# A change to a kernel

A Trainium2 kernel in Tile. Each change is traced through the code before it is run; then its result is given, and at the end why.

## The reference

~~~python
import jax, jax.numpy as jnp
from jax import lax
import numpy as np
D_MODEL = 1024
BATCH = 1
SEQ = 2048
DEPTH = 1
MIX_WIDTH = D_MODEL
HEAD_DIM = 64
ATTN_WIDTH = MIX_WIDTH // 2
ATTN_HEADS = ATTN_WIDTH // HEAD_DIM
SGU_WIDTH = MIX_WIDTH - ATTN_WIDTH
SGU_GROUP_DIM = 64
SGU_GROUPS = SGU_WIDTH // SGU_GROUP_DIM
SGU_CHUNK = 128
DILATED_PATTERNS = ((128, 1), (512, 4), (2048, 16))
BLOCK_Q = 128
ROPE_THETA = 500000.0
ROT_DIM = HEAD_DIM // 4
ROT_HALF = ROT_DIM // 2
D_FF = ((8 * D_MODEL // 3 + 255) // 256) * 256
IN_PROJ_WIDTH = 3 * ATTN_WIDTH + 2 * SGU_WIDTH
RMS_EPS = 1e-6
LN_EPS = 1e-5
kernel_name = "hymba_dilated_attn_gmlp_sandwich_block"
def rms_norm(x, gain):
    xf = x.astype(jnp.float32)
    y = xf * lax.rsqrt(jnp.mean(xf * xf, axis=-1, keepdims=True) + RMS_EPS)
    return (y * gain.astype(jnp.float32)).astype(x.dtype)
def layer_norm(x, gain, bias):
    xf = x.astype(jnp.float32)
    mu = jnp.mean(xf, axis=-1, keepdims=True)
    xc = xf - mu
    y = xc * lax.rsqrt(jnp.mean(xc * xc, axis=-1, keepdims=True) + LN_EPS)
    return (y * gain.astype(jnp.float32) + bias.astype(jnp.float32)).astype(x.dtype)
def partial_rotary(x, positions):
    inv_freq = ROPE_THETA ** (-jnp.arange(0, ROT_DIM, 2, dtype=jnp.float32) / ROT_DIM)
    ang = positions.astype(jnp.float32)[:, :, None, None] * inv_freq
    cos, sin = jnp.cos(ang), jnp.sin(ang)
    xf = x.astype(jnp.float32)
    x1 = xf[..., :ROT_HALF]
    x2 = xf[..., ROT_HALF:ROT_DIM]
    out = jnp.concatenate([x1 * cos - x2 * sin, x2 * cos + x1 * sin, xf[..., ROT_DIM:]], axis=-1)
    return out.astype(x.dtype)
def dilated_window_attention(q, k, v, window, dilation):
    B, H, S, Dh = q.shape
    L = S // dilation
    W = window // dilation
    nblk = -(-L // BLOCK_Q)
    Lp = nblk * BLOCK_Q
    def strided(t):
        return t.reshape(B, H, L, dilation, Dh).transpose(0, 1, 3, 2, 4)
    qs, ks, vs = strided(q), strided(k), strided(v)
    qs = jnp.pad(qs, ((0, 0), (0, 0), (0, 0), (0, Lp - L), (0, 0)))
    kv_pad = ((0, 0), (0, 0), (0, 0), (W, Lp - L), (0, 0))
    kp = jnp.pad(ks, kv_pad)
    vp = jnp.pad(vs, kv_pad)
    blk = jnp.arange(nblk)[:, None]
    col = jnp.arange(BLOCK_Q + W)[None, :]
    idx = blk * BLOCK_Q + col
    kb = kp[:, :, :, idx]
    vb = vp[:, :, :, idx]
    qb = qs.reshape(B, H, dilation, nblk, BLOCK_Q, Dh)
    scale = 1.0 / np.sqrt(HEAD_DIM)
    s = jnp.einsum('bhrnqd,bhrnkd->bhrnqk', qb, kb,
                   preferred_element_type=jnp.float32) * scale
    row = jnp.arange(BLOCK_Q)[:, None]
    dist = row + W - jnp.arange(BLOCK_Q + W)[None, :]
    key_pos = jnp.arange(nblk)[:, None, None] * BLOCK_Q + jnp.arange(BLOCK_Q + W)[None, None, :] - W
    mask = (dist >= 0)[None] & (dist <= W)[None] & (key_pos >= 0)
    s = jnp.where(mask, s, jnp.finfo(jnp.float32).min)
    m = jnp.max(s, axis=-1, keepdims=True)
    p = jnp.exp(s - m)
    denom = jnp.sum(p, axis=-1, keepdims=True)
    o = jnp.einsum('bhrnqk,bhrnkd->bhrnqd', p, vb.astype(jnp.float32)) / denom
    lse = (m + jnp.log(denom))[..., 0]
    o = o.reshape(B, H, dilation, Lp, Dh)[:, :, :, :L]
    lse = lse.reshape(B, H, dilation, Lp)[:, :, :, :L]
    o = o.transpose(0, 1, 3, 2, 4).reshape(B, H, S, Dh)
    lse = lse.transpose(0, 1, 3, 2).reshape(B, H, S)
    return o, lse
def dilated_mixture_attention(q, k, v):
    outs, lses = [], []
    for window, dilation in DILATED_PATTERNS:
        o, lse = dilated_window_attention(q, k, v, window, dilation)
        outs.append(o)
        lses.append(lse)
    wts = jax.nn.softmax(jnp.stack(lses, axis=0), axis=0)
    o = jnp.sum(wts[..., None] * jnp.stack(outs, axis=0), axis=0)
    return o.astype(q.dtype)
def spatial_gating(u, v, ln_gain, ln_bias, w_spatial, b_spatial):
    B, S, _ = u.shape
    u = jax.nn.gelu(u, approximate=False)
    v = layer_norm(jax.nn.gelu(v, approximate=False), ln_gain, ln_bias)
    vc = v.reshape(B, S // SGU_CHUNK, SGU_CHUNK, SGU_GROUPS, SGU_GROUP_DIM)
    causal = jnp.tril(jnp.ones((SGU_CHUNK, SGU_CHUNK), dtype=bool))
    w = jnp.where(causal[None], w_spatial, 0.0).astype(v.dtype)
    mixed = jnp.einsum('gij,bnjgc->bnigc', w, vc) + b_spatial.T[:, :, None].astype(v.dtype)
    return u * mixed.reshape(B, S, SGU_WIDTH)
def setup_inputs(seed: int = 0) -> dict:
    key = jax.random.key(seed)
    ks = jax.random.split(key, 20)
    f32 = jnp.float32
    def nrm(k, shape, scale):
        return jax.random.normal(k, shape, f32) * scale
    def gain(k, width):
        return 1.0 + 0.05 * jax.random.normal(k, (DEPTH, width), f32)
    x = jax.random.normal(ks[0], (BATCH, SEQ, D_MODEL), f32)
    offsets = jax.random.randint(ks[1], (BATCH, 1), 0, 4096, dtype=jnp.int32)
    positions = (jnp.arange(SEQ, dtype=jnp.int32)[None, :] + offsets).astype(jnp.int32)
    return {
        "x": x,
        "positions": positions,
        "pre_mix_norm": gain(ks[2], D_MODEL),
        "w_in": nrm(ks[3], (DEPTH, D_MODEL, IN_PROJ_WIDTH), D_MODEL ** -0.5),
        "sgu_ln_gain": gain(ks[4], SGU_WIDTH),
        "sgu_ln_bias": nrm(ks[5], (DEPTH, SGU_WIDTH), 0.02),
        "sgu_w_spatial": nrm(ks[6], (DEPTH, SGU_GROUPS, SGU_CHUNK, SGU_CHUNK), 0.5 * SGU_CHUNK ** -0.5),
        "sgu_b_spatial": 1.0 + nrm(ks[7], (DEPTH, SGU_GROUPS, SGU_CHUNK), 0.1),
        "attn_out_norm": gain(ks[8], ATTN_WIDTH),
        "sgu_out_norm": gain(ks[9], SGU_WIDTH),
        "w_out": nrm(ks[10], (DEPTH, MIX_WIDTH, D_MODEL), MIX_WIDTH ** -0.5),
        "post_mix_norm": gain(ks[11], D_MODEL),
        "pre_ffn_norm": gain(ks[12], D_MODEL),
        "w_gate": nrm(ks[13], (DEPTH, D_MODEL, D_FF), D_MODEL ** -0.5),
        "w_up": nrm(ks[14], (DEPTH, D_MODEL, D_FF), D_MODEL ** -0.5),
        "w_down": nrm(ks[15], (DEPTH, D_FF, D_MODEL), D_FF ** -0.5),
        "post_ffn_norm": gain(ks[16], D_MODEL),
    }
def reference(x, positions, pre_mix_norm, w_in, sgu_ln_gain, sgu_ln_bias, sgu_w_spatial,
              sgu_b_spatial, attn_out_norm, sgu_out_norm, w_out, post_mix_norm,
              pre_ffn_norm, w_gate, w_up, w_down, post_ffn_norm):
    B, S, _ = x.shape
    for l in range(DEPTH):
        h = rms_norm(x, pre_mix_norm[l])
        proj = h @ w_in[l]
        q, k, v_a, u, v_s = jnp.split(
            proj, [ATTN_WIDTH, 2 * ATTN_WIDTH, 3 * ATTN_WIDTH, 3 * ATTN_WIDTH + SGU_WIDTH], axis=-1)
        q = partial_rotary(q.reshape(B, S, ATTN_HEADS, HEAD_DIM), positions).transpose(0, 2, 1, 3)
        k = partial_rotary(k.reshape(B, S, ATTN_HEADS, HEAD_DIM), positions).transpose(0, 2, 1, 3)
        v_a = v_a.reshape(B, S, ATTN_HEADS, HEAD_DIM).transpose(0, 2, 1, 3)
        attn = dilated_mixture_attention(q, k, v_a)
        attn = attn.transpose(0, 2, 1, 3).reshape(B, S, ATTN_WIDTH)
        sgu = spatial_gating(u, v_s, sgu_ln_gain[l], sgu_ln_bias[l],
                             sgu_w_spatial[l], sgu_b_spatial[l])
        mixed = jnp.concatenate([rms_norm(attn, attn_out_norm[l]),
                                 rms_norm(sgu, sgu_out_norm[l])], axis=-1)
        y = mixed @ w_out[l]
        x = x + rms_norm(y, post_mix_norm[l])
        h = rms_norm(x, pre_ffn_norm[l])
        f = (jax.nn.silu(h @ w_gate[l]) * (h @ w_up[l])) @ w_down[l]
        x = x + rms_norm(f, post_ffn_norm[l])
    return x
_drawn_inputs = setup_inputs
def setup_inputs(seed=0):
    import zlib
    import numpy as np
    out = dict(_drawn_inputs(seed))
    spreads = {}
    factors = {'sgu_ln_gain': 6.077, 'sgu_ln_bias': 32.533}
    for name, (base, spread) in spreads.items():
        noise = np.random.default_rng([zlib.crc32(name.encode()), seed]).standard_normal(out[name].shape)
        drawn = base * np.exp(spread * noise) if base else spread * noise
        out[name] = __import__('jax').numpy.asarray(drawn.astype(out[name].dtype))
    for name, factor in factors.items():
        out[name] = (out[name] * factor).astype(out[name].dtype)
    return out
~~~

## The kernel

This version passes the check below. Parts that the changes do not touch are left out, as marked.

~~~python
from contextlib import ExitStack
from itertools import islice
import numpy as np
import concourse.bass as bass
import concourse.tile as tile
from concourse import mybir
from concourse.masks import make_identity
F32 = mybir.dt.float32
F32R = mybir.dt.float32r
I32 = mybir.dt.int32
AF = mybir.ActivationFunctionType
ALU = mybir.AluOpType
PSUM = bass.MemoryType.PSUM
DRAM = bass.MemoryType.DRAM
P = 128
SEQ = 2048
DM = 1024
NM = 4
TB = 512
NH = 8
HD = 64
DFF = 2816
NFF = DFF // P
NG = NFF // 2
PROD = (1, 2, 5, 6, 3, 7, 4)
KT = DM // P
NEG = -1.0e30
RMS_EPS = 1e-6
# ... lines 29 to 32 left out
    for _ in range(n):
# ... lines 34 to 57 left out
W_RAW = 3
HP_W = 1000
HP_E = 1000
HP_Q = 200
HP_O = 100
HP_P = -20
WARM = 24
W_KEPT = 10
SU_AT = 1
XR = 1
# ... lines 68 to 82 stand in the diff
C_TRIL = 1152
C_FREQ = 1280
C_W = 1281
class Body:
    def __init__(self, tc, ctx, t):
        self.tc, self.nc, self.ctx, self.t = tc, tc.nc, ctx, t
        self.const = ctx.enter_context(tc.tile_pool(name="const", bufs=1))
        self.dram = ctx.enter_context(tc.tile_pool(name="scr", bufs=1, space=DRAM))
        self.early = ExitStack()
        self.psd = self.early.enter_context(tc.tile_pool(name="psd", bufs=4, space=PSUM))
        self.psq = self.early.enter_context(tc.tile_pool(name="psq", bufs=2, space=PSUM))
        self.psv = self.early.enter_context(tc.tile_pool(name="psv", bufs=2, space=PSUM))
        self.tiny = ctx.enter_context(tc.tile_pool(name="tiny", bufs=1))
        self.wp = self.early.enter_context(tc.tile_pool(name="wp", bufs=1))
        d = self.dram
        self.kT = [[d.tile([512, TB], F32, name=f"kT{m}_{s}") for s in range(2)] for m in range(NM)]
        self.qT = [[d.tile([512, TB], F32, name=f"qT{m}_{s}") for s in range(2)] for m in range(NM)]
        self.vD = [d.tile([NH, TB, P], F32, name=f"vD{m}") for m in range(NM)]
        self.wc = [[[d.tile([P, 512], F32, name=f"wc{c}_{k}_{s}") for s in range(2)] for k in range(KT)]
                   for c in range(5)]
        self.seen = [False] * 5
        self.h = [None] * NM
# ... lines 105 to 113 stand in the diff
        self.hD = d.tile([KT, 2, P, TB], F32, name="hD")
        self.rA = [d.tile([2 * TB], F32, name=f"rA{x}") for x in range(2)]
    def dma(self, out, in_):
        if out.dtype == F32R:
            out = out.bitcast(F32)
        if in_.dtype == F32R:
            in_ = in_.bitcast(F32)
        self.nc.sync.dma_start(out, in_)
    def rstd(self, ss, n, inv_n, eps, name, parts=P):
        v = self.nc.vector
        a = self.tiny.tile([parts, n], F32, name=name + "_a", tag="rs_a", bufs=2, padded_shape=[P, 32])
        y = self.tiny.tile([parts, n], F32, name=name + "_y", tag="rs_y", bufs=5, padded_shape=[P, 32])
        w = self.tiny.tile([parts, n], F32, name=name + "_w", tag="rs_w", bufs=2, padded_shape=[P, 32])
        v.tensor_scalar(a, ss, inv_n, eps, ALU.mult, ALU.add)
        v.tensor_scalar(y.bitcast(I32), a.bitcast(I32), 1, None, ALU.logical_shift_right)
        v.tensor_scalar(y.bitcast(I32), y.bitcast(I32), -1, 0x5F3759DF, ALU.mult, ALU.add)
        for _ in range(3):
            v.scalar_tensor_tensor(w, y, -0.5, y, ALU.mult, ALU.mult)
            v.tensor_tensor(w, w, a, ALU.mult)
            v.scalar_tensor_tensor(y, w, 1.5, y, ALU.add, ALU.mult)
        return y
    def wtile(self, src, perm=False, shape=None, save=None, pool=None, bufs=None):
        nc = self.nc
        pool, bufs = (pool, bufs) if pool else (self.wp, W_SPL)
        raw = self.wp.tile([P, 512], F32, name="w_raw", tag="w_raw", bufs=W_RAW)
        hi = pool.tile([P, 512], F32R, name="w_hi", tag="w_hi", bufs=bufs)
        lo = pool.tile([P, 512], F32R, name="w_lo", tag="w_lo", bufs=bufs)
        dst = raw if shape is None else raw.rearrange("p (a b) -> p a b", a=shape)
# ... lines 142 to 162 left out
    def group(self, nk, load, mms, evac, tail=2):
        nc = self.nc
        banks = [self.psd.tile([P, 512], F32, name="d", tag="d") for _ in range(4)]
        def emit(k, w, b):
            ops = mms(k, w, b)
            for j, (lhsT, rhs) in enumerate(ops):
                nc.tensor.matmul(banks[b], lhsT, rhs, start=(k == 0 and j == 0),
                                 stop=(k == nk - 1 and j == len(ops) - 1))
        for k in range(nk - tail):
            w = load(k)
            for b in range(4):
                emit(k, w, b)
            yield
        ws = [load(k) for k in range(nk - tail, nk)]
        for b in range(4):
            for k in range(nk - tail, nk):
                emit(k, ws[k - nk + tail], b)
            with self.tc.high_priority(HP_E):
                evac(b, banks[b])
            yield
# ... lines 183 to 188 left out
    def setup_gains(self):
        nc, t, c, pool = self.nc, self.t, self.const, self.su_pool
        self.gT = c.tile([P, 40], F32, name="gT")
# ... lines 192 to 196 left out
        ps = self.psq.tile([P, 512], F32, name="qk", tag="qk")
# ... lines 198 to 212 left out
        for scale, nparts in ((2048.0, 4), (1.0, 3)):
# ... lines 214 to 226 left out
        for src, dst in ((s, self.sinD), (c, self.cosD)):
# ... lines 228 to 236 left out
        for half in range(2):
# ... lines 238 to 247 left out
    def prep(self, src, pool, tag, gcol, hi, lo, r=None, first=False):
        nc = self.nc
        def load(n):
            xs[n] = pool.tile([P, 4, 512], F32, name="xs", tag=tag[0], bufs=tag[1])
            for j in range(4):
                self.dma(xs[n][:, j, :], src[j * P:(j + 1) * P, 512 * n:512 * n + 512])
                yield
        xs = [None, None]
        if r is None:
            ss = self.tiny.tile([P, 2, 4], F32, name="ss", tag="ss", bufs=4)
            if first:
                drain(load(0), load(1))
# ... lines 260 to 285 left out
    def stats(self, m, pool):
        nc = self.nc
        ss = self.tiny.tile([P, 2, 4], F32, name="ss", tag="ss", bufs=4)
        for n in range(2):
            for j in range(4):
                xr = pool.tile([P, 512], F32, name="xst", tag="xst", bufs=2)
# ... lines 292 to 296 left out
        self.r0[m] = self.tiny.tile([P, 4], F32, name="r0", tag="r0", bufs=2)
# ... lines 298 to 304 left out
    def ip_load2(self, c, pool):
# ... lines 306 to 308 left out
        def load(k):
            kept[k] = self.wtile(w_in[k, :, c * 512:(c + 1) * 512], perm=c < 2, pool=pool, bufs=W_KEPT)
            return kept[k]
# ... lines 312 to 319 left out
    def ip_start(self, m, pool, first=False):
        hh, hl = self.ip_tiles(m, pool)
        yield from self.prep(self.t["x"][0, m * TB:(m + 1) * TB], self.ip, ("big", 4), 0, hh, hl, self.r0[m], first)
# ... lines 323 to 327 left out
    def ip_again(self, m):
        h = self.ip_tiles(m, self.ip)
        for k in range(KT):
            for i in range(2):
                self.dma(h[i][k], self.hD[k, i])
            yield
# ... lines 334 to 339 left out
    def feat(self, m):
        hh, hl = self.h[m]
        def mms(k, w, b):
            s = slice(b * P, (b + 1) * P)
            return ((w[0][:, s], hh[k]), (w[0][:, s], hl[k]), (w[1][:, s], hh[k]))
        return mms
    def rotary(self, m, pool, tabs, n=1):
        rows = slice(m * TB, (m + 1) * TB)
        cs = pool.tile([P, TB], F32, name="cs", tag="cs", bufs=n)
        sn = pool.tile([P, TB], F32, name="sn", tag="sn", bufs=n)
        for half in range(2):
# ... lines 351 to 353 left out
    def ip_kq(self, m, sec, load, tabs):
        nc, pool, v = self.nc, self.ip, self.nc.vector
        scr = (self.qT, self.kT)[sec][m]
        def evac(b, ps):
            cs, sn = tabs[m]
            oh = pool.tile([P, TB], F32R, name="io", tag="io", bufs=4)
            ol = pool.tile([P, TB], F32R, name="io", tag="io", bufs=4)
            ohv, olv, src = self.s4(oh), self.s4(ol), self.i4(ps)
            if b == 0:
                u = pool.tile([P, TB], F32, name="rot", tag="io", bufs=4)
                w = pool.tile([P, TB], F32, name="rot", tag="io", bufs=4)
                v.scalar_tensor_tensor(u[0:64], ps[64:128], -1.0, sn[64:128], ALU.mult, ALU.mult)
                v.tensor_tensor(u[64:128], ps[0:64], sn[0:64], ALU.mult)
                v.tensor_tensor(w, ps, cs, ALU.mult)
                v.tensor_tensor(w, w, u, ALU.add)
                src = self.i4(w)
            nc.scalar.copy(ohv, src)
            v.tensor_tensor(olv, src, ohv.bitcast(F32), ALU.subtract)
            self.dma(scr[0][b * P:(b + 1) * P, :], oh)
            self.dma(scr[1][b * P:(b + 1) * P, :], ol)
        yield from self.group(KT, load, self.feat(m), evac)
    def ip_v(self, m, load):
        nc, pool, v = self.nc, self.ip, self.nc.vector
        def evac(b, ps):
            pv = ps.rearrange("p (h e d) -> p h e d", h=4, e=2)
            for e in range(2):
                vo = pool.tile([P, 4, 2, HD], F32R, name="io", tag="io", bufs=4)
                nc.scalar.copy(vo[:, :, e, :], pv[:, :, e, :])
                v.tensor_tensor(vo[:, :, 1 - e, :], pv[:, :, e, :], vo[:, :, e, :].bitcast(F32), ALU.subtract)
                self.dma(self.vD[m][e::2, b * P:(b + 1) * P, :].rearrange("h p d -> p h d"),
                         vo.rearrange("p h s d -> p h (s d)"))
        yield from self.group(KT, load, self.tok(m), evac)
    def ip_qkv(self, m):
        tabs = {}
        self.rotary(m, self.ip, tabs)
        yield from self.ip_kq(m, 1, self.ip_load(1), tabs)
        yield from self.ip_kq(m, 0, self.ip_load(0), tabs)
        yield from self.ip_v(m, self.ip_load(2))
    def ip_su(self, m):
# ... lines 393 to 421 left out
    def ip_gate(self, m):
# ... lines 423 to 425 left out
        ws = pool.tile([P, 2, 8, P], F32R, name="ws", tag="big", bufs=4)
        self.dma(ws, self.wsD)
        for _ in range(GATE_LAG):
# ... lines 429 to 450 left out
        for _ in range(GATE_LAG):
# ... lines 452 to 470 left out
    def stacks(self, x, h):
        nc, pool = self.nc, self.ap
        nkm = 2 * (x + 1)
        def rows(scr):
# ... lines 475 to 477 left out
        ks = [pool.tile([P, TB], F32R, name="ks", tag="ks", bufs=4) for _ in range(nkm)]
# ... lines 479 to 551 left out
    def scores(self, x, h, st):
        nc, v, pool = self.nc, self.nc.vector, self.ap
        ks, k1, nf, qs, ql = self.stacks(x, h)
# ... lines 555 to 563 left out
        for r in range(4):
            for pr in range(x + 1):
                us = []
                for m in (2 * pr, 2 * pr + 1) if pr < x else (2 * pr + 1, 2 * pr):
                    last = m == 2 * x + 1
# ... lines 569 to 631 left out
    def mix(self, x, h, st, pair):
# ... lines 633 to 644 left out
        if h % 2 == 0:
            pair["at"] = pool.tile([P, 1024], F32, name="at", tag="at", bufs=1)
            pair["un"] = pool.tile([P, 1024], F32, name="un2", tag="un2", bufs=1)
            pair["rb"] = pool.tile([P, 1024], F32, name="rb", tag="rb", bufs=1)
        at, un2, rb = pair["at"], pair["un"], pair["rb"]
        seen = set()
        cnt = 0
        for phase in range(2):
# ... lines 653 to 662 left out
            last = {b: len(outs) - 1 - outs[::-1].index(b) for b in (0, 1)}
            cnt = 0
            todo = []
# ... lines 666 to 733 left out
        self.to_row(red[0:32], dd, "dn")
        self.dma(rb[A], dd.partition_broadcast(64))
        if h % 2 == 1:
            for mm in range(2):
                c = slice(512 * mm, 512 * mm + 512)
                v.tensor_tensor(at[:, c], at[:, c], un2[:, c], ALU.add)
                t3 = at[:, c].rearrange("p (i r) -> p r i", r=4)
                v.tensor_tensor(t3, t3, rb.rearrange("p (r m i) -> p r m i", r=4, m=2)[:, :, mm, :], ALU.mult)
                self.dma(self.aT[2 * x + mm][h // 2], at[:, c])
            if h == 1:
                nc.scalar.activation(self.ssq[x], at, AF.Square)
            else:
                nc.scalar.activation(un2, at, AF.Square)
                v.tensor_tensor(self.ssq[x], self.ssq[x], un2, ALU.add)
        yield
    def attn_norm(self, x):
        red = self.lanes(self.ssq[x], ALU.add, "an")
# ... lines 751 to 757 stand in the diff
        grow = []
        for n in range(2):
# ... lines 760 to 766 stand in the diff
            if i < 8:
# ... lines 768 to 773 stand in the diff
                v.tensor_tensor(y[n][:, b, :], ps, grow[n], ALU.mult)
            yield from self.group(n_k, lambda k, n=n: load(k, n), ops, evac)
        for i in range(XR):
            fetch(i)
# ... lines 778 to 802 stand in the diff
                    self.dma(raw, self.aT[m][kt])
                    v.tensor_tensor(raw, raw, rb, ALU.mult)
                    g = self.gT[:, 8 + kt:9 + kt]
                    nc.scalar.activation(ah[kt], raw, AF.Copy, scale=g)
                    v.scalar_tensor_tensor(al[kt], raw, g, ah[kt].bitcast(F32), ALU.mult, ALU.subtract)
                else:
                    self.dma(raw, self.sT[m][kt - 4])
                    nc.scalar.copy(ah[kt], raw)
                    v.tensor_tensor(al[kt], raw, ah[kt].bitcast(F32), ALU.subtract)
        w_out = t["w_out"][0].rearrange("(k p) c -> k p c", p=P)
        def ops(k, w, b):
            s = slice(b * P, (b + 1) * P)
            k = order[k]
# ... lines 816 to 822 stand in the diff
        lo = self.fw.tile([P, 512], F32R, name="wl", tag="wl", bufs=F_SPL)
        hv, lv = hi, lo
        if len(src.shape) == 3:
            hv, lv = (t.rearrange("p (a b) -> p a b", a=src.shape[1]) for t in (hi, lo))
        with self.tc.high_priority(HP_W):
            nc.scalar.copy(hv, src)
            nc.vector.tensor_tensor(lv, src, hv.bitcast(F32), ALU.subtract)
        return hi, lo
    def gain_b(self, i, ps, slot, b=None):
        nc, v, q = self.nc, self.nc.vector, self.nc.gpsimd
        A, B, D, E = (slot(n) for n in range(4))
        with self.tc.high_priority(HP_E):
            if i == 1:
                nc.scalar.copy(A, ps)
            elif i == 2:
                v.tensor_tensor(E, ps, A, ALU.add)
            elif i == 5:
                nc.scalar.copy(B, ps)
            elif i in (6, 4):
                v.tensor_tensor(A, ps, A, ALU.add)
            elif i == 3:
                v.tensor_tensor(D, ps, A, ALU.add)
                q.tensor_tensor(D, D, B, ALU.add)
# ... lines 846 to 854 stand in the diff
        self.th = th
        def keep(i, kt, src):
            hi = self.hp.tile([P, TB], F32R, name="th", tag="th", bufs=28)
            lo = self.hp.tile([P, TB], F32R, name="tl", tag="tl", bufs=28)
# ... lines 859 to 878 stand in the diff
            keep(2, kt, b21)
            keep(3, kt, b22)
            yield
            q.tensor_tensor(b11, b12, b11, ALU.subtract)
            q.tensor_tensor(b12, b22, b12, ALU.subtract)
            q.tensor_tensor(b22, b22, b11, ALU.subtract)
            q.tensor_tensor(b21, b21, b22, ALU.subtract)
            keep(5, kt, b11)
            keep(7, kt, b12)
            yield
# ... lines 889 to 906 stand in the diff
                with self.tc.high_priority(HP_W):
                    q.tensor_tensor(s1, a21, a22, ALU.add)
                    q.tensor_tensor(s2, s1, a11, ALU.subtract)
                    q.tensor_tensor(s4, a12, s2, ALU.subtract)
                    q.tensor_tensor(s3, a11, a21, ALU.subtract)
                left = {1: a11, 2: a12, 3: s4, 4: a22, 5: s1, 6: s2, 7: s3}
                slots = [pool.tile([P, TB], F32, name="fs", tag="fs", bufs=F_OUT) for _ in range(4)]
                for i in PROD:
                    hi, lo = self.split(left[i])
                    ps = self.psf.tile([P, 512], F32, name="d", tag="d", bufs=6)
                    for k in range(4):
                        c = slice(k * P, k * P + P)
                        h, l = self.th[i][k]
                        for n, (a, b) in enumerate(((hi, h), (hi, l), (lo, h))):
                            nc.tensor.matmul(ps, a[:, c], b, start=(k == 0 and n == 0), stop=(k == 3 and n == 2))
# ... lines 922 to 927 stand in the diff
            a12, a22, a21, a11 = both[1]
            s1, s2, s4 = (pool.tile([P, TB], F32, name="fc", tag="fc", bufs=F_CMB) for _ in range(3))
            q.tensor_tensor(s1, a21, a22, ALU.add)
            q.tensor_tensor(s2, s1, a11, ALU.subtract)
# ... lines 932 to 951 stand in the diff
        grow = pool.tile([P, 2, 512], F32, name="gr", tag="gr", bufs=1)
        self.dma(grow.rearrange("p n c -> p (n c)"), t["post_ffn_norm"][0].partition_broadcast(P))
        ss = self.tiny.tile([P, 2, 2, 4], F32, name="ssf", tag="ssf", bufs=2)
        right = {1: lambda k: wd[2 * k, :, 0:512], 2: lambda k: wd[2 * k + 1, :, 0:512],
# ... lines 956 to 972 stand in the diff
        def evac(i, b, ps):
            self.gain_b(i, ps, lambda n: slots[n][:, b, :])
            if i not in done:
                return
# ... lines 977 to 984 stand in the diff
        def finish(blk):
            v.tensor_tensor(ss[:, blk, 0, :], ss[:, blk, 0, :], ss[:, blk, 1, :], ALU.add)
            r = self.rstd(ss[:, blk, 0, :], 4, 1.0 / DM, RMS_EPS, "po")
            rows(blk, range(4), lambda j: r[:, j:j + 1])
        for i in PROD:
            banks = [self.psf.tile([P, 512], F32, name="d", tag="d", bufs=6) for _ in range(4)]
            def mm(b, k, w):
                s = slice(b * P, (b + 1) * P)
                for n, (a, c) in enumerate(((w[0], w[2]), (w[0], w[3]), (w[1], w[2]))):
                    nc.tensor.matmul(banks[b], a[:, s], c, start=(k == 0 and n == 0), stop=(k == NG - 1 and n == 2))
            for k in range(NG - 2):
                w = load(i, k)
                for b in range(4):
                    mm(b, k, w)
                yield
            tail = [load(i, k) for k in (NG - 2, NG - 1)]
            for b in range(4):
                for n, w in enumerate(tail):
                    mm(b, NG - 2 + n, w)
                evac(i, b, banks[b])
# ... lines 1005 to 1012 stand in the diff
    live = {0: a, 1: b}
    while live:
        if 1 not in live or (0 in live and ia * nb <= ib * na):
            w = 0
        else:
            w = 1
        try:
            next(live[w])
        except StopIteration:
            del live[w]
        if w == 0:
            ia += 1
        else:
            ib += 1
        yield
def drain(*gens):
    for g in gens:
        for _ in g:
            pass
def chain(*gens):
    for g in gens:
        yield from g
# ... lines 1035 to 1037 left out
def merge(a, na, b, nb):
    drain(_merge(a, na, b, nb))
def build(tc, t):
    with ExitStack() as ctx:
        b = Body(tc, ctx, t)
        b.junk = b.const.tile([P, 512], mybir.dt.bfloat16, name="junk")
        ipx = ExitStack()
        ip = ipx.enter_context(tc.tile_pool(name="ip", bufs=1, side="left"))
        b.ip = ip
        with tc.tile_pool(name="sp", bufs=1, side="right") as sp:
            with tc.tile_pool(name="su", bufs=1) as su:
                b.setup(su)
                drain(b.ip_start(0, sp, True))
# ... lines 1051 to 1058 left out
                drain(_merge(g, 10 - SU_AT, chain(islice(p, 8), call(b.rotary, 0, sp, tabs, 2), p), 17))
            with tc.tile_pool(name="su2", bufs=1) as su:
                b.spatial(su)
            b.rotary(1, sp, tabs, 2)
            drain(_merge(chain(b.ip_kq(1, 1, w[1][1], tabs), *(b.ip_kq(m, 0, w[0][m], tabs) for m in range(2)),
                               *(b.ip_v(m, w[2][m]) for m in range(2))), 50, chain(b.ip_keep(0), b.stats(2, sp), b.stats(3, sp)),
                         36))
        atx = ExitStack()
        at = atx.enter_context(tc.tile_pool(name="at", bufs=1, side="right"))
# ... lines 1068 to 1071 left out
        def heads(x):
            st, pair = {}, {}
            yield from b.scores(x, 0, st)
            for h in range(NH):
                ahead = b.scores(x, h + 1, st) if h + 1 < NH else iter(())
                for step in b.mix(x, h, st, pair):
                    yield
                    if step:
                        next(ahead, None)
                        yield
# ... lines 1082 to 1126 stand in the diff
def kernel(**inputs):
    import concourse.bacc as _bacc
    from concourse.bass_utils import run_bass_kernel_spmd as _run
    nc = _bacc.Bacc("TRN2", target_bir_lowering=False, num_devices=1)
    arrays, args = {}, {}
    for name in _INS:
        a = np.ascontiguousarray(inputs[name])
        arrays[f"in_{name}"] = a
        args[name] = nc.dram_tensor(f"in_{name}", a.shape, mybir.dt.from_np(a.dtype), kind="ExternalInput").ap()
    c = shape_constants()
    arrays["consts"] = c
    args["consts"] = nc.dram_tensor("consts", c.shape, F32, kind="ExternalInput").ap()
    args["out"] = nc.dram_tensor("out", (1, SEQ, DM), F32, kind="ExternalOutput").ap()
# ... lines 1140 to 1143 left out
~~~

## The check

Each version is built for the chip and then run in the instruction-level simulator with its race detector on. The run must end, and the outputs must be finite and agree with the reference within bounds. A version can fail by a data race, a semaphore race, a deadlock, NaN or inf, wrong values, a read of memory that it has not written, or a refusal by the build. The simulator fills memory that was never written with NaN and refuses most reads of bytes that still belong to an earlier tile. Tile gives a tile its slot at its first write; tiles of one tag take their slots in the order in which the code first writes them, while other ready work may be reordered; a deadlock over slots is found when the kernel is built.

## Change 1, to the kernel above

~~~diff
--- before.py
+++ after.py
@@ -68,15 +68,15 @@
 PV_LAG = 1
 GATE_LAG = 1
 PV_BUF = 3
+R1 = 1.2
+R2 = 1.1
+W_SPL = 4
+ST_AT = 12
 F_SPL = 4
-F_RAW = 5
+F_RAW = 4
 F_SUM = 6
 F_OUT = 10
 F_CMB = 4
-H_SPLIT = 0.55
-R1 = 1.2
-R2 = 1.1
-W_SPL = 4
 C_S4A = 0
 C_S4B = 512
 C_P1 = 896
@@ -105,9 +105,10 @@
         self.su = {}
         self.r0 = [None] * NM
         self.r1 = [None] * NM
-        self.fS = [[[d.tile([P, TB], F32, name=f"fS{x}_{i}_{g}") for g in range(NG)] for i in range(8)]
-                   for x in range(2)]
+        self.fD = [d.tile([NFF, P, TB], F32, name=f"fD{m}") for m in range(2)]
+        self.fS = [[d.tile([P, TB], F32, name=f"fS{i}_{g}") for g in range(NG)] for i in range(8)]
         self.tS = [[d.tile([P, TB], F32, name=f"tS{i}_{g}") for g in range(NG)] for i in range(8)]
+        self.rR = [d.tile([TB], F32, name=f"rR{m}") for m in range(NM)]
         self.aT = [d.tile([4, P, TB], F32, name=f"aT{m}") for m in range(NM)]
         self.sT = [d.tile([4, P, TB], F32, name=f"sT{m}") for m in range(NM)]
         self.x1 = [d.tile([TB, DM], F32, name=f"x1_{m}") for m in range(NM)]
@@ -751,7 +752,10 @@
         r = self.rstd(red[0:32], 32, 1.0 / 512, RMS_EPS, "an", parts=32)
         self.to_row(r, self.rA[x], "an")
         yield
-    def out_rows(self, m, n_k, load, ops, res, gain, dst):
+    def ff_pools(self, pool, apool):
+        self.fp = pool
+        self.fa = apool
+    def out_rows(self, m, n_k, load, ops, res, gain, dst, keep):
         nc, v, pool = self.nc, self.nc.vector, self.fp
         y = [pool.tile([P, 4, 512], F32, name="y", tag="y", bufs=2) for _ in range(2)]
         ss = self.tiny.tile([P, 2, 4], F32, name="ssy", tag="ssy", bufs=3)
@@ -760,7 +764,8 @@
             g = pool.tile([P, 512], F32, name="grow", tag="grow", bufs=1)
             self.dma(g, self.t[gain][0, 512 * n:512 * n + 512].partition_broadcast(P))
             grow.append(g)
-        sk = self.tiny.tile([P, 2, 4], F32, name="ssk", tag="ssk", bufs=3)
+        if keep:
+            sk = self.tiny.tile([P, 2, 4], F32, name="ssk", tag="ssk", bufs=3)
         xs = {}
         todo = [(n, j) for n in range(2) for j in range(4)]
         def fetch(i):
@@ -768,6 +773,14 @@
                 n, j = todo[i]
                 xs[i] = pool.tile([P, 512], F32, name="xr", tag="xr", bufs=XR)
                 self.dma(xs[i], res[j * P:(j + 1) * P, 512 * n:512 * n + 512])
+        def row(i, r):
+            n, j = todo[i]
+            yj = y[n][:, j, :]
+            v.scalar_tensor_tensor(yj, yj, r, xs[i], ALU.mult, ALU.add)
+            self.dma(dst[j * P:(j + 1) * P, 512 * n:512 * n + 512], yj)
+            if keep:
+                nc.scalar.activation(self.junk, yj, AF.Square, accum_out=sk[:, n, j:j + 1])
+            fetch(i + XR)
         for n in range(2):
             def evac(b, ps, n=n):
                 nc.scalar.activation(self.junk, ps, AF.Square, accum_out=ss[:, n, b:b + 1])
@@ -778,25 +791,25 @@
         v.tensor_tensor(ss[:, 0, :], ss[:, 0, :], ss[:, 1, :], ALU.add)
         r = self.rstd(ss[:, 0, :], 4, 1.0 / DM, RMS_EPS, "po")
         for i, (n, j) in enumerate(todo):
-            yj = y[n][:, j, :]
-            v.scalar_tensor_tensor(yj, yj, r[:, j:j + 1], xs[i], ALU.mult, ALU.add)
-            self.dma(dst[j * P:(j + 1) * P, 512 * n:512 * n + 512], yj)
-            nc.scalar.activation(self.junk, yj, AF.Square, accum_out=sk[:, n, j:j + 1])
-            fetch(i + XR)
-        v.tensor_tensor(sk[:, 0, :], sk[:, 0, :], sk[:, 1, :], ALU.add)
-        r1 = self.rstd(sk[:, 0, :], 4, 1.0 / DM, RMS_EPS, "pk")
-        self.r1[m] = self.tiny.tile([P, 4], F32, name="r1", tag="r1", bufs=NM)
-        v.tensor_copy(self.r1[m], r1)
+            row(i, r[:, j:j + 1])
+        if keep:
+            v.tensor_tensor(sk[:, 0, :], sk[:, 0, :], sk[:, 1, :], ALU.add)
+            r1 = self.rstd(sk[:, 0, :], 4, 1.0 / DM, RMS_EPS, "pk")
+            if m >= 2:
+                self.dma(self.rR[m].rearrange("(j p) -> p j", p=P), r1)
+            else:
+                self.r1[m] = self.tiny.tile([P, 4], F32, name="r1", tag="r1", bufs=2)
+                v.tensor_copy(self.r1[m], r1)
         yield
     def out_proj(self, m):
         nc, t, v, pool = self.nc, self.t, self.nc.vector, self.fp
-        ah = [pool.tile([P, TB], F32R, name="ah", tag="ah", bufs=KT) for _ in range(KT)]
-        al = [pool.tile([P, TB], F32R, name="al", tag="al", bufs=KT) for _ in range(KT)]
-        rb = pool.tile([P, TB], F32, name="rbw", tag="tmp", bufs=3)
+        ah = [self.fa.tile([P, TB], F32R, name="ah", tag="ah", bufs=KT) for _ in range(KT)]
+        al = [self.fa.tile([P, TB], F32R, name="al", tag="al", bufs=KT) for _ in range(KT)]
+        rb = pool.tile([P, TB], F32, name="rbw", tag="tmp", bufs=4)
         order = [4, 5, 6, 7, 0, 1, 2, 3]
         with self.tc.high_priority(HP_O):
             for kt in order:
-                raw = pool.tile([P, TB], F32, name="araw", tag="tmp", bufs=3)
+                raw = pool.tile([P, TB], F32, name="araw", tag="tmp", bufs=4)
                 if kt < 4:
                     if kt == 0:
                         self.dma(rb, self.rA[m // 2][(m % 2) * TB:(m % 2 + 1) * TB].partition_broadcast(P))
@@ -816,7 +829,64 @@
             return ((ah[k][:, s], w[0]), (ah[k][:, s], w[1]), (al[k][:, s], w[0]))
         rows = slice(m * TB, (m + 1) * TB)
         yield from self.out_rows(m, KT, lambda k, n: self.wtile(w_out[order[k], :, 512 * n:512 * n + 512]), ops,
-                                 t["x"][0, rows], "post_mix_norm", self.x1[m])
+                                 t["x"][0, rows], "post_mix_norm", self.x1[m], True)
+    def ffn_prep(self, m):
+        pool = self.fp
+        ah = [self.fa.tile([P, TB], F32R, name="ah", tag="ah", bufs=KT) for _ in range(KT)]
+        al = [self.fa.tile([P, TB], F32R, name="al", tag="al", bufs=KT) for _ in range(KT)]
+        self.act = ah, al
+        yield from self.prep(self.x1[m], self.fa, ("xs", 1), 16, ah, al, self.r1[m])
+    def ffn_up(self, m):
+        nc, t, v, pool = self.nc, self.t, self.nc.vector, self.fp
+        ah, al = self.act
+        wg = t["w_gate"][0].rearrange("(k p) c -> p k c", p=P)
+        wu = t["w_up"][0].rearrange("(k p) c -> p k c", p=P)
+        self.f = [None] * NFF, [None] * NFF
+        for g in range(NFF // 2):
+            cols = slice(256 * g, 256 * g + 256)
+            def load(k):
+                ks = slice(2 * k, 2 * k + 2)
+                return (self.wtile(wg[:, ks, cols], shape=2), self.wtile(wu[:, ks, cols], shape=2))
+            def feat(k, w, b):
+                wh, wl = w[b // 2]
+                out = []
+                for kk in range(2):
+                    s = slice(256 * kk + 128 * (b % 2), 256 * kk + 128 * (b % 2) + 128)
+                    kt = 2 * k + kk
+                    out += [(wh[:, s], ah[kt]), (wh[:, s], al[kt]), (wl[:, s], ah[kt])]
+                return out
+            hold = {}
+            def evac(b, ps, g=g, hold=hold):
+                if b < 2:
+                    s = pool.tile([P, TB], F32, name="sil", tag="tmp", bufs=4)
+                    nc.scalar.activation(s, ps, AF.Silu)
+                    hold[b] = s
+                else:
+                    s = hold[b - 2]
+                    v.tensor_tensor(s, ps, s, ALU.mult)
+                    ff = 2 * g + b % 2
+                    self.dma(self.fD[m][ff], s)
+            yield from self.group(KT // 2, load, feat, evac, tail=1)
+    def fsplit(self, ff, s, pool, nb):
+        fh, fl = self.f
+        fh[ff] = pool.tile([P, TB], F32R, name="fh", tag="fh", bufs=nb)
+        fl[ff] = pool.tile([P, TB], F32R, name="fl", tag="fl", bufs=nb)
+        self.nc.scalar.copy(fh[ff], s)
+        self.nc.vector.tensor_tensor(fl[ff], s, fh[ff].bitcast(F32), ALU.subtract)
+    def ffn_down(self, m):
+        t, pool = self.t, self.fp
+        wd = t["w_down"][0].rearrange("(k p) c -> k p c", p=P)
+        fh, fl = self.f
+        def load_d(k, n):
+            s = pool.tile([P, TB], F32, name="araw", tag="tmp", bufs=4)
+            self.dma(s, self.fD[m][k])
+            self.fsplit(k, s, pool, 2)
+            return self.wtile(wd[k, :, 512 * n:512 * n + 512]) + (fh[k], fl[k])
+        def ops(k, w, b):
+            s = slice(b * P, (b + 1) * P)
+            return ((w[2][:, s], w[0]), (w[2][:, s], w[1]), (w[3][:, s], w[0]))
+        rows = slice(m * TB, (m + 1) * TB)
+        yield from self.out_rows(m, NFF, load_d, ops, self.x1[m], "post_ffn_norm", t["out"][0, rows], False)
     def split(self, src):
         nc = self.nc
         hi = self.fw.tile([P, 512], F32R, name="wh", tag="wh", bufs=F_SPL)
@@ -846,9 +916,9 @@
             else:
                 v.tensor_tensor(A, ps, A, ALU.add)
                 q.tensor_tensor(B, B, A, ALU.add)
-    def ffn_pools(self, hp, fw, psf):
+    def st_pools(self, hp, fw, psf):
         self.hp, self.fw, self.psf = hp, fw, psf
-    def ffn_prep(self, x, pool):
+    def st_prep(self, pool):
         nc, v, q = self.nc, self.nc.vector, self.nc.gpsimd
         names = (1, 2, 3, 4, 5, 6, 7)
         th = {i: [None] * 4 for i in names}
@@ -859,20 +929,22 @@
             nc.scalar.copy(hi, src)
             v.tensor_tensor(lo, src, hi.bitcast(F32), ALU.subtract)
             th[i][kt] = hi, lo
+        rr = [pool.tile([P, TB], F32, name="rr", tag="rr", bufs=2) for _ in range(2)]
+        for blk in range(2):
+            self.dma(rr[blk], self.rR[2 + blk].partition_broadcast(P))
         for kt in range(4):
             qd = pool.tile([P, 4, TB], F32, name="qd", tag="qd", bufs=1)
             for blk in range(2):
-                m = 2 * x + blk
                 for half in range(2):
-                    xs = pool.tile([P, 4, P], F32, name="xs", tag="xs", bufs=1)
+                    xs = pool.tile([P, 4, P], F32, name="xs", tag="xs", bufs=2)
                     c = (4 * half + kt) * P
-                    self.dma(xs, self.x1[m].rearrange("(j p) c -> p j c", p=P)[:, :, c:c + P])
+                    self.dma(xs, self.x1[2 + blk].rearrange("(j p) c -> p j c", p=P)[:, :, c:c + P])
                     ps = self.psq.tile([P, 512], F32, name="qk", tag="qk")
                     for j in range(4):
-                        v.tensor_scalar(xs[:, j], xs[:, j], self.r1[m][:, j:j + 1], None, ALU.mult)
                         nc.tensor.transpose(ps[:, j * P:(j + 1) * P], xs[:, j, :], self.ident)
                     g = 16 + 4 * half + kt
-                    nc.scalar.activation(qd[:, 2 * half + blk, :], ps, AF.Copy, scale=self.gT[:, g:g + 1])
+                    v.scalar_tensor_tensor(qd[:, 2 * half + blk, :], ps, self.gT[:, g:g + 1], rr[blk], ALU.mult,
+                                           ALU.mult)
                     yield
             b11, b12, b21, b22 = (qd[:, i, :] for i in range(4))
             keep(1, kt, b11)
@@ -889,18 +961,19 @@
             keep(6, kt, b22)
             keep(4, kt, b21)
             yield
-    def ffn_up(self, x, pool):
+    def st_up(self, pool):
         nc, t, v, q = self.nc, self.t, self.nc.vector, self.nc.gpsimd
         ws = [t[n][0].rearrange("(k p) c -> p k c", p=P) for n in ("w_gate", "w_up")]
-        wd = t["w_down"][0].rearrange("(k p) c -> k p c", p=P)
-        def raw(shape):
-            return self.fw.tile(shape, F32, name="raw", tag="raw", bufs=F_RAW, padded_shape=[P, 1024])
         for g in range(NG):
             both = []
-            for w in ws:
+            wr = pool.tile([P, 2, 1024], F32, name="wd", tag="wd", bufs=1)
+            self.dma(wr, t["w_down"][0, 256 * g:256 * g + 256].rearrange("(k p) c -> p k c", p=P))
+            for n, w in enumerate(ws):
                 r = []
                 for j in range(2):
-                    r.append(raw([P, 1024]).rearrange("p (k c) -> p k c", k=4))
+                    r.append((self.fw.tile([P, 1024], F32, name="raw", tag="raw", bufs=F_RAW) if n == 0 else
+                              pool.tile([P, 1024], F32, name="rau", tag="rau", bufs=2)).rearrange(
+                                  "p (k c) -> p k c", k=4))
                     self.dma(r[j], w[:, 4 * j:4 * j + 4, 256 * g:256 * g + 256])
                 a11, a12, a21, a22 = (r[j][:, :, P * i:P * i + P] for i in range(2) for j in range(2))
                 s1, s2, s3, s4 = (pool.tile([P, 4, P], F32, name="ss", tag="ss", bufs=F_SUM) for _ in range(4))
@@ -922,6 +995,14 @@
                     self.gain_b(i, ps, lambda n: slots[n])
                     yield
                 both.append(slots)
+                if len(both) == 1:
+                    b11, b12, b21, b22 = (wr[:, i, 512 * j:512 * j + 512] for i in range(2) for j in range(2))
+                    v.tensor_tensor(b11, b12, b11, ALU.subtract)
+                    v.tensor_tensor(b12, b22, b12, ALU.subtract)
+                    v.tensor_tensor(b22, b22, b11, ALU.subtract)
+                    v.tensor_tensor(b21, b21, b22, ALU.subtract)
+                    for i, b in ((5, b11), (7, b12), (6, b22), (4, b21)):
+                        self.dma(self.tS[i][g], b)
             for gt, up in zip(*both):
                 nc.scalar.activation(gt, gt, AF.Silu)
                 v.tensor_tensor(up, gt, up, ALU.mult)
@@ -932,20 +1013,9 @@
             q.tensor_tensor(s4, a12, s2, ALU.subtract)
             q.tensor_tensor(a21, a11, a21, ALU.subtract)
             for i, a in ((1, a11), (2, a12), (5, s1), (6, s2), (3, s4), (7, a21), (4, a22)):
-                self.dma(self.fS[x][i][g], a)
-            if x == 0:
-                r0, r1 = raw([P, 1024]), raw([P, 1024])
-                self.dma(r0, wd[2 * g])
-                self.dma(r1, wd[2 * g + 1])
-                b11, b12, b21, b22 = r0[:, 0:512], r0[:, 512:1024], r1[:, 0:512], r1[:, 512:1024]
-                q.tensor_tensor(b11, b12, b11, ALU.subtract)
-                q.tensor_tensor(b12, b22, b12, ALU.subtract)
-                q.tensor_tensor(b22, b22, b11, ALU.subtract)
-                q.tensor_tensor(b21, b21, b22, ALU.subtract)
-                for i, b in ((5, b11), (7, b12), (6, b22), (4, b21)):
-                    self.dma(self.tS[i][g], b)
+                self.dma(self.fS[i][g], a)
             yield
-    def ffn_down(self, x, pool, last):
+    def st_down(self, pool):
         nc, t, v, q = self.nc, self.t, self.nc.vector, self.nc.gpsimd
         wd = t["w_down"][0].rearrange("(k p) c -> k p c", p=P)
         slots = [pool.tile([P, 4, 512], F32, name="sl", tag="sl", bufs=4) for _ in range(4)]
@@ -956,17 +1026,17 @@
                  3: lambda k: wd[2 * k + 1, :, 512:1024]}
         def load(i, k):
             r = self.fw.tile([P, 2, 512], F32, name="raw", tag="raw", bufs=F_RAW)
-            self.dma(r[:, 0], self.fS[x][i][k])
+            self.dma(r[:, 0], self.fS[i][k])
             self.dma(r[:, 1], right[i](k) if i in right else self.tS[i][k])
             return self.split(r[:, 0]) + self.split(r[:, 1])
         ends = {0: (1, 0), 1: (1, 1), 2: (0, 1), 3: (0, 0)}
         done = {2: 3, 3: 2, 7: 1, 4: 0}
         def rows(blk, js, r):
-            dst = t["out"][0, (2 * x + blk) * TB:(2 * x + blk + 1) * TB]
+            dst = t["out"][0, (2 + blk) * TB:(3 + blk) * TB]
             for j in js:
                 for n in range(2):
-                    xr = pool.tile([P, 512], F32, name="xr", tag="xr", bufs=4 if last else 1)
-                    self.dma(xr, self.x1[2 * x + blk][j * P:(j + 1) * P, 512 * n:512 * n + 512])
+                    xr = pool.tile([P, 512], F32, name="xr", tag="xr", bufs=4)
+                    self.dma(xr, self.x1[2 + blk][j * P:(j + 1) * P, 512 * n:512 * n + 512])
                     yj = slots[[s for s in ends if ends[s] == (blk, n)][0]][:, j, :]
                     v.scalar_tensor_tensor(yj, yj, r(j), xr, ALU.mult, ALU.add)
                     self.dma(dst[j * P:(j + 1) * P, 512 * n:512 * n + 512], yj)
@@ -977,8 +1047,8 @@
             blk, n = ends[done[i]]
             c = slots[done[i]][:, b, :]
             nc.scalar.activation(self.junk, c, AF.Square, accum_out=ss[:, blk, n, b:b + 1])
-            q.tensor_tensor(c, c, grow[:, n, :], ALU.mult)
-            if i == 4 and last:
+            (v if i == 4 else q).tensor_tensor(c, c, grow[:, n, :], ALU.mult)
+            if i == 4:
                 v.tensor_tensor(ss[:, 1, 0, b:b + 1], ss[:, 1, 0, b:b + 1], ss[:, 1, 1, b:b + 1], ALU.add)
                 r = self.rstd(ss[:, 1, 0, b:b + 1], 1, 1.0 / DM, RMS_EPS, "po")
                 rows(1, (b,), lambda j: r)
@@ -1005,8 +1075,6 @@
                 yield
             if i == 3:
                 finish(0)
-        if not last:
-            finish(1)
         yield
 def _merge(a, na, b, nb):
     ia = ib = 0
@@ -1082,45 +1150,38 @@
                 for _ in ahead:
                     yield
             yield from b.attn_norm(x)
-        L = GATE_LAG + 4
-        def su(m, nxt=None):
-            yield from b.ip_su(m)
-            g = b.ip_gate(m)
-            yield from islice(g, L)
-            if nxt is None:
-                yield from g
-            else:
-                yield from _merge(b.ip_start(nxt, ip), 16, g, L)
-        w0 = chain(su(1, 2), b.ip_qkv(2), su(2, 3), b.ip_qkv(3))
-        merge(w0, 2 * (20 + L + 20 + 30), heads(0), 175 * R1)
-        h1 = heads(1)
-        n1 = 8 * 29 + 1
-        drain(_merge(chain(su(3), b.ip_again(0), su(0)), 2 * (20 + 2 * L) + 8, islice(h1, int(n1 * H_SPLIT)),
-                     int(n1 * H_SPLIT)))
+        G = 8 + 2 * GATE_LAG
+        g0 = b.ip_gate(0)
+        w1 = chain(b.ip_su(1), b.ip_again(0), _merge(b.ip_su(0), 10, b.ip_gate(1), G), islice(g0, GATE_LAG + 4),
+                   _merge(b.ip_start(2, ip), 16, g0, GATE_LAG + 4), b.ip_su(2),
+                   _merge(b.ip_qkv(2), 30, b.ip_gate(2), 2 * G), b.ip_start(3, ip), b.ip_su(3),
+                   _merge(b.ip_qkv(3), 30, b.ip_gate(3), 2 * G))
+        merge(w1, 4 * 50 + 24 + 4 * G, heads(0), 175 * R1)
         ipx.close()
-        opx = ExitStack()
-        b.fp = opx.enter_context(tc.tile_pool(name="op", bufs=1, side="left"))
-        merge(chain(b.out_proj(0), b.out_proj(1)), 42, h1, n1 - int(n1 * H_SPLIT))
+        ffx, fax = ExitStack(), ExitStack()
+        ff = ffx.enter_context(tc.tile_pool(name="ff", bufs=1, side="left"))
+        fa = fax.enter_context(tc.tile_pool(name="fa", bufs=1, side="left"))
+        b.ff_pools(ff, fa)
+        merge(chain(b.out_proj(0), b.out_proj(1), b.ffn_prep(0), b.ffn_up(0),
+                    _merge(b.ffn_down(0), 49, b.ffn_prep(1), 12), b.ffn_up(1)), 269, heads(1), (8 * 29 + 1) * R2)
         atx.close()
+        drain(b.out_proj(2), b.out_proj(3))
+        fax.close()
         hp = ctx.enter_context(tc.tile_pool(name="hp", bufs=1, side="right"))
-        b.ffn_pools(hp, None, None)
+        b.st_pools(hp, None, None)
         with tc.tile_pool(name="pp", bufs=1, side="right") as pp:
-            merge(chain(b.out_proj(2), b.out_proj(3)), 42, b.ffn_prep(0, pp), 28)
-        opx.close()
+            d1 = b.ffn_down(1)
+            drain(islice(d1, ST_AT))
+            merge(d1, 49 - ST_AT, b.st_prep(pp), 28)
+        ffx.close()
         b.early.close()
         fw = ctx.enter_context(tc.tile_pool(name="fw", bufs=1, side="left"))
         psf = ctx.enter_context(tc.tile_pool(name="psf", bufs=1, space=PSUM))
-        b.psq = ctx.enter_context(tc.tile_pool(name="psq2", bufs=2, space=PSUM))
-        b.ffn_pools(hp, fw, psf)
-        for x in range(2):
-            with tc.tile_pool(name="up", bufs=1, side="left") as up:
-                drain(b.ffn_up(x, up))
-            with tc.tile_pool(name="dn", bufs=1, side="left") as dn:
-                if x == 0:
-                    with tc.tile_pool(name="pp", bufs=1, side="right") as pp:
-                        merge(b.ffn_down(0, dn, False), 92, b.ffn_prep(1, pp), 28)
-                else:
-                    drain(b.ffn_down(1, dn, True))
+        b.st_pools(hp, fw, psf)
+        with tc.tile_pool(name="up", bufs=1, side="left") as up:
+            drain(b.st_up(up))
+        with tc.tile_pool(name="dn", bufs=1, side="left") as dn:
+            drain(b.st_down(dn))
 _INS = ["x", "positions", "pre_mix_norm", "w_in", "sgu_ln_gain", "sgu_ln_bias", "sgu_w_spatial", "sgu_b_spatial",
         "attn_out_norm", "sgu_out_norm", "w_out", "post_mix_norm", "pre_ffn_norm", "w_gate", "w_up", "w_down",
         "post_ffn_norm"]
~~~

### Trace

1. The diff, hunk by hunk.
- Constants: `F_RAW` 5 to 4, `ST_AT = 12` added, `H_SPLIT` removed.
- `__init__`: new DRAM tiles `fD[m]` and `rR[m]`; `fS` loses its `x` index.
- `out_rows`: flag `keep`; `r1` goes to DRAM `rR[m]` for m ≥ 2; tag `r1` goes to 2 slots.
- `out_proj`: `ah`/`al` move to pool `fa`; tag `tmp` goes from 3 to 4 slots.
- New `ffn_prep`, `ffn_up`, `fsplit`, `ffn_down` for blocks 0 and 1: tags `ah`, `al`, `xs` in `fa`; `tmp`, `fh`, `fl`, `y`, `grow`, `xr` in `ff`; PSUM tag `d` in `psd`.
- `st_prep`: scaling by `rr` after the transpose; `xs` 2 slots.
- `st_up`: tags `wd`, `rau`; the `tS` combination moves to VectorE, earlier in the loop.
- `st_down`: blocks 2 and 3 only; `xr` 4 slots.
- `build`: new order of in-projection work, new pool lifetimes, `psq2` removed.

2. In-projection order. The chain runs `ip_su(1)`, then `ip_again(0)`, which reloads `hD` (written through `ip_keep(0)` in the earlier, unchanged merge), then `ip_su(0)` with `ip_gate(1)`. Can `ip_su(0)` overwrite state that `ip_gate(1)` reads, or exhaust tag `big` (4 slots) while gate 1 holds `ws`? The state is `self.su = {}`, and the bodies of `ip_su` and `ip_gate` are left out, so the slot count cannot be formed. The merges `_merge(b.ip_qkv(2), 30, b.ip_gate(2), 2 * G)` sit in the same position: `ip_kq` uses tags `io`, `cs`, `sn`, and the gate's other tags are unprinted. With G = 10, a miscount only shifts the interleave, since `_merge` drains whichever generator stays live.

3. Who writes `sT`? `g0` is finished inside `_merge(b.ip_start(2, ip), 16, g0, ...)`; gates 1, 2, 3 are also in `w1`. All of `w1` is drained before `ipx.close()`, ahead of `out_proj(0)`. `heads(1)` is traced after `ip_qkv(3)`, and `out_proj(2)` follows `attn_norm(1)`, which writes `rA[1]`.

4. Tags `ah`/`al`, 8 slots each. Order of sets: `out_proj(0)`, `out_proj(1)`, `ffn_prep(0)`, `ffn_prep(1)`, `out_proj(2)`, `out_proj(3)`. Set 3 is last read by `ffn_up(0)`; `ffn_prep(1)` is merged with `ffn_down(0)`, which reads `fh`/`fl`, not `ah`. Set 4 is last read by `ffn_up(1)`, traced before `out_proj(2)`. `ffn_up` binds `ah, al = self.act` on its first step, after its prep has run in the chain. No set waits on a later reader.

5. `ffn_up` indices. `load(k)` returns gate and up tiles of shape [128, 512], each loaded from a [128, 2, 256] source, for k = 0..3. For b = 1, kk = 1, `s` = 384:512, which is k-tile 2k+1, columns 128:256 of the group. Banks 0, 1 hold gate, banks 2, 3 hold up. `ff = 2 * g + b % 2` gives 0, 1 for g = 0, 10, 11 for g = 5 and 20, 21 for g = 10, so all 22 slices of `fD[m]` are written. Six matmuls per bank per k; `start` only at k = 0, j = 0, and each bank is its own tile. With `tail=1` two `w_hi` tiles are live for the tail against `W_SPL = 4`.

6. Operands there. `v.tensor_tensor(s, ps, s, ALU.mult)` has one PSUM input; the Trainium skill, "PSUM — Partial Sum Buffer", allows a VectorE instruction at most one. `s` is written by the Silu activation for b = 0, 1 and read at b = 2, 3 through `hold`; two of four `tmp` slots are held.

7. `ffn_down` slots. Per k: one `tmp`, one `fh`, one `fl`, one weight pair. In `group`, k = 0..19 are loaded and consumed singly; `ws = [load(k) for k in range(nk - tail, nk)]` loads k = 20, 21 together, exactly the `nb = 2` slots, freed once k = 18, 19 matmuls end. The tuple carries `fh[k]`, so the reload for n = 1 cannot confuse tiles. The lhsT is `fh[:, s]` (feature rows, token columns), the output is tokens by 512 columns. Yields: 2 × (20 + 4) + 1 = 49, matching the merge constant.

8. `self.f` is reset in `ffn_up(1)` after `ffn_down(0)` has ended; `ffn_down(1)` binds the new lists. `fD[1]` is complete before `d1` starts.

9. `grow` with one slot: `grow[1]`'s DMA waits for the n = 0 evacuations although it is traced ahead of the weight loads. It is ready work that may be reordered, and the n = 0 matmuls depend on nothing behind that tag. `y` (2 slots) of one `out_rows` is released by its own `dst` stores and, with `keep`, the Square activations that read it, which need no later tile.

10. Small tags. `r1` has two tiles (m = 0, 1) for two slots. `rs_y` (5 slots): `r1` for m ≥ 2 is released by its DMA. `self.rR[m].rearrange("(j p) -> p j", p=P)` stores token j·128 + p from `r1[p, j]`, 512 single-element runs, far below the descriptor limit. Whether the builder accepts this strided destination rests on unprinted behaviour; the Trainium skill, "DMA: Bandwidth & Descriptors", describes a non-contiguous last dim as lowering to one descriptor per element.

11. `st_prep`. `ps` column j·128 + t is token j·128 + t, and `rr[blk]` broadcasts `rR[2 + blk]` in that order. The result is (ps × gain) × r, equal to the removed scaling. Inputs: one PSUM tensor, one SBUF pointer scalar, one SBUF tensor. `rR[2]`, `rR[3]`, `x1[2]`, `x1[3]` are written in `drain(b.out_proj(2), b.out_proj(3))`. `self.psq` is still the early pool here, and no printed line of `st_up` or `st_down` uses it after `b.early.close()`.

12. `st_up`. `wr[:, i]` is row block 2g + i, matching the old `r0`/`r1`; the four subtractions keep their order, and Tile orders the in-place steps. `wr` (1 slot) is freed by the four `tS` stores of the same g. `raw` now takes two tiles per g with four slots; `rau` takes two with two slots, freed after `split(left[4])` of the previous up weight. `tS[4..7][g]` and `fS[1..7][g]` are written for g = 0..10 before `st_down`.

13. `st_down`. `done` finishes slot 3 (i = 2), slot 2 (i = 3), then `finish(0)` with both halves of block 0 present. Slot 1 ends at i = 7, so `ss[:, 1, 1, b]` exists when i = 4 adds it. The gain multiply at i = 4 moves to VectorE on SBUF operands, after the Square that reads `c`.

14. Space per partition during the merge with `heads(1)`: `ff` = y 16 + grow 2 + xr 2 + tmp 8 + fh/fl 8 = 36 KiB; `fa` = 32 + xs 8 = 40 KiB; total 76 against 58 KiB for the old `op`. Pool `at` is unprinted, so no total follows. With `hp` (112) and `pp` (8 + 4 + 4): 112 + 16 + 36 + `wp` (22 or more) = 186 KiB. In `st_up`: `hp` 112, `fw` 32, `up` 8 + 8 + 12 + 20 + 8 = 56, total 200 KiB, against the old 112 + 36 + 40 + `psq2`-free 0 = 188. `const` and `tiny` come on top, against about 208 KiB; `const` is not fully printed, so the byte sum cannot be completed.

15. Weighing. No fault follows from the printed lines. The open risks, in order: a space refusal in `st_up` or beside `at`, then a slot cycle on `big` in the unprinted gate code. The riskiest new access is the broadcast read of `rR[2 + blk]`, closed by `self.dma(self.rR[m].rearrange("(j p) -> p j", p=P), r1)` traced earlier in `out_proj`. The forecast is a pass, with refusal for space as the next most likely outcome.

Verdict before the run: it passes the check (chance of passing: 62 in 100).

### Result

The version passed the check. It also gave the right result on a Trainium2 chip.

## Why change 1 passed

A near version produced NaN or inf:

~~~text
NonfiniteError: tS5_0_320 has 65536 nan elements, 100%
~~~

From that version to this one:

~~~diff
--- before.py
+++ after.py
@@ -996,5 +996,5 @@
                     yield
                 both.append(slots)
-                if n == 0:
+                if len(both) == 1:
                     b11, b12, b21, b22 = (wr[:, i, 512 * j:512 * j + 512] for i in range(2) for j in range(2))
                     v.tensor_tensor(b11, b12, b11, ALU.subtract)
~~~

The most fragile place is the single write of `tS[4..7][g]`, which this change moved inside the loop `for n, w in enumerate(ws)` of `st_up`. `st_down` reads those tiles through `right[i](k) if i in right else self.tS[i][k]`, and no other printed line writes them.

The rule comes from the code, as Python scoping: the product loop `for n, (a, b) in enumerate(((hi, h), (hi, l), (lo, h)))` runs in the same function and rebinds `n`, so `n` is 2 when `both.append(slots)` is reached, for gate and up alike. The near version's `if n == 0:` is therefore never true; the four subtractions and the `tS` stores are never traced. `PROD` starts 1, 2, 5, and 1 and 2 are in `right`, so the first `tS` read is `tS[5][0]`. That matches the message: `tS5_0_320`, 65536 = 128 × 512 elements, 100% NaN, the simulator's fill for unwritten memory.

`if len(both) == 1:` does not depend on `n`. It is true once per g, after the gate product, so all 11 × 4 = 44 tiles are written before `st_down`. The earlier `if n == 0` that picks `raw` or `rau` is safe because it runs before the rebinding. This version was also right on a chip; the near version on a chip: not run.

The trace in hindsight. Step 12 decided it, stating that `tS[4..7][g]` is written for g = 0..10, but it never tested `len(both) == 1` or noticed the rebinding of `n`.

Step 14 holds in "the old 112 + 36 + 40 ... = 188": the old `fw` was 5 × 4 + 8 + 8 = 36 and the old `up` 12 + 20 + 8 = 40, which does give 188, so the sum stands; its `pp` and `ff` sums recount too. 

Steps 2, 10 and 14 rested on left-out lines or unprinted builder behaviour. The pass settles them: space fits, no slot cycle on `big`, and the strided `rR` store builds.

To carry over. When a block that is the only writer of a scratch tile moves under a condition inside a loop, evaluate the condition's variable at that line, checking whether an inner `for` of the same function has rebound the name.
